# A change to a kernel

A Trainium2 kernel in raw Bass. Each change is traced through the code before it is run; then its result is given, and at the end why.

## The inputs

From the reference program:

~~~python
D_MODEL = 1024
BATCH = 1
SEQ = 512
DEPTH = 1
GRID_W = 64
CTX_LEN = 256
MIX_W = D_MODEL
NA_HEADS = 8
NA_HEAD_DIM = 64
NA_W = NA_HEADS * NA_HEAD_DIM
NA_KH = 8
NA_KW = 16
SGU_GROUPS = 8
SGU_W = MIX_W - NA_W
SGU_GROUP_DIM = SGU_W // SGU_GROUPS
SGU_CHUNK = 128
IN_COLS = 3 * NA_W + 2 * SGU_W
N_GROUPS = 4
EXPERTS_PER_GROUP = 4
N_EXPERTS = N_GROUPS * EXPERTS_PER_GROUP
TOP_K = 2
D_EXPERT = D_MODEL // 2
N_MOD = 6
EPS = 1e-6
DEPTH_2 = 2
D_MIX = D_MODEL
D_CONV = D_MIX // 4
D_LRU = D_MIX // 4
D_ATTN = D_MIX // 2
CONV_KERNEL = 31
LRU_HEADS = 4
LRU_HEAD_DIM = D_LRU // LRU_HEADS
LRU_CONV = 4
LRU_C = 8.0
HEAD_DIM = 64
N_Q_HEADS = D_ATTN // HEAD_DIM
N_KV_HEADS = 2
GQA_REP = N_Q_HEADS // N_KV_HEADS
KV_DIM = N_KV_HEADS * HEAD_DIM
WINDOW = 128
BLOCK = 128
REL_BUCKETS = 32
REL_MAX_DIST = 128
D_FF = 2816
ALPHA = (2.0 * DEPTH_2) ** 0.25
BETA = (8.0 * DEPTH_2) ** -0.25
LN_EPS = 1e-5
D_IN = 2 * D_CONV + 2 * D_LRU + D_ATTN + 2 * KV_DIM
def setup_inputs(seed=0):
    out = dict(first_inputs(seed))
    for name, value in second_inputs(seed + 1).items():
        if name != "x":
            out[name + "_2"] = value
    return out
def setup_inputs(seed=0):
    import zlib
    import numpy as np
    out = dict(_drawn_inputs(seed))
    spreads = {}
    factors = {'q_gain': 8.0,
     'k_gain': 8.0,
     'rpb': 8.0,
     'sgu_ln': 200.0,
     'sgu_b': 200.0,
     'out_gain': 16.587,
     'rg_b': 200.0,
     're_b': 200.0,
     'conv_dw_b_2': 8.0,
     'conv_ln_g_2': 3.138,
     'conv_ln_b_2': 8.0,
     'lru_conv_b_2': 3.857,
     'lru_ba_2': 64.0,
     'lru_bx_2': 31.638,
     'attn_sinks_2': 23.436,
     'rg_w': 2.889,
     're_w': 3.533,
     'w1': 2.746,
     'rel_bias_2': 2.782}
    for name, (base, spread) in spreads.items():
        noise = np.random.default_rng([zlib.crc32(name.encode()), seed]).standard_normal(out[name].shape)
        drawn = base * np.exp(spread * noise) if base else spread * noise
        out[name] = __import__('jax').numpy.asarray(drawn.astype(out[name].dtype))
    for name, factor in factors.items():
        out[name] = (out[name] * factor).astype(out[name].dtype)
    return out
~~~

## The kernel

This version passes the check below. Parts that the changes do not touch are left out, as marked.

~~~python
import concourse.bass as bass
from concourse import mybir
from contextlib import ExitStack
import numpy as np
import math
f32 = mybir.dt.float32
f32r = mybir.dt.float32r
ALU = mybir.AluOpType
ACT = mybir.ActivationFunctionType
AX = mybir.AxisListType
ds = bass.ds
P = 128
SEQ = 512
D = 1024
KC = D // P
TB = SEQ // P
HALF = 512
# ... lines 18 to 33 left out
BAND = 2 * P
NEG = -1e30
# ... lines 36 to 38 left out
CTX = 256
CB_ = CTX // P
EPS = 1e-6
NCOL = 5
NB_ROWS = 8
# ... lines 44 to 47 left out
WCOLS = 32
QCOLS = 16
SKEW = (NDR + 1) * RP
WIN = NB_ROWS * WCOLS
W_FROM = [0, 8, 24, 32]
W_KIND = [0, 1, 1, 2]
GROUPS, EPG, EXPERTS = 4, 4, 16
D_EXP = 512
MAX_BLOCKS = 23
N_WIN = 4 * 7
AW = 512
AN = D // AW
N_FIRST = N_WIN + 8
class Tile:
    def __init__(self, at, pairs=0):
        self.at, self.pairs, self.slot = at, pairs, at % 2
# ... lines 64 to 67 left out
class DistanceRows:
    def __init__(self, nc, room, sem, A, PS):
        self.nc, self.A, self.PS = nc, A, PS
# ... lines 71 to 73 left out
        self.loaded, self.product, self.ready, self.stored = [sem("dist_" + n) for n in ("loaded", "product", "ready", "stored")]
# ... lines 75 to 78 left out
    def stores(self, sp):
        sp.wait_ge(self.ready, 1)
        for h in range(QH):
            sp.dma_start(self.rows[h:h + 1, :, :], self.by_dist[h:h + 1, :].unsqueeze(1).to_broadcast([1, P, DIST])).then_inc(self.stored, 16)
# ... lines 83 to 93 left out
def shared(nc, ctx):
    S = Shared()
    sb = lambda n, shape, dt=f32: ctx.enter_context(nc.sbuf_tensor(n, shape, dt))
    sem = lambda n: ctx.enter_context(nc.semaphore(n))
    S.xtok = sb("xtok", [P, TB, D])
    S.xT_hi = sb("xT_hi", [P, KC, SEQ], f32r)
    S.xT_lo = sb("xT_lo", [P, KC, SEQ], f32r)
    S.raw = sb("w_raw", [P, 2, D])
    S.whi = sb("w_part_hi", [P, 2, D], f32r)
    S.wlo = sb("w_part_lo", [P, 2, D], f32r)
    S.ident = sb("identity", [P, P])
    S.PS = ctx.enter_context(nc.psum_tensor("PS", [P, 8, 512], f32))
    S.w_loaded = [sem("w_loaded0"), sem("w_loaded1")]
    S.w_hi, S.w_lo, S.w_used = sem("w_hi_ready"), sem("w_lo_ready"), sem("w_used")
    return S
def first_block(nc, ctx0, S, A, stop=None):
    xtok, xT_hi, xT_lo, raw, whi, wlo, ident, PS = S.xtok, S.xT_hi, S.xT_lo, S.raw, S.whi, S.wlo, S.ident, S.PS
# ... lines 111 to 113 left out
    def sem(n):
        own_sems.append(nc.alloc_semaphore(n))
        return own_sems[-1]
    def sb(c, n, shape, dt=f32):
        return c.enter_context(nc.sbuf_tensor(n, shape, dt))
# ... lines 119 to 136 left out
    ga_row = sb(ctx, "ga_row", [P, D])
# ... lines 138 to 145 left out
    ys = nc.dram_tensor("expert_rows", [MAX_BLOCKS * P, D], f32, kind="Internal").ap()
    xs_rows = nc.dram_tensor("slot_rows", [(MAX_BLOCKS + 1) * P, D], f32, kind="Internal").ap()
    s_in, s_c, s_cb, s_scb = sem("x_loaded"), sem("c_loaded"), sem("c_silu"), sem("c_bcast")
    s_aw = [sem(f"ada_w{k}") for k in range(5)]
    s_brow, s_x = sem("ada_bias_rows"), sem("x_in")
    s_mtr = sem("ada_tr")
    s_mm, s_mod, s_bias = sem("ada_mm"), sem("ada_out"), sem("ada_bias")
    s_rt, s_rpb, s_rpr, s_rps = sem("ssum_root"), sem("rpb_in"), sem("rpb_rows_sem"), sem("rpb_pad")
# ... lines 154 to 161 left out
    shf_new, scf_new, gf_new = [sb(ada, n, [P, D]) for n in ("shf_new", "scf_new", "gf_new")]
    late_rows = nc.dram_tensor("late_rows", [3, D], f32, kind="Internal").ap()
    s_late, s_late_out = sem("late_rows_ready"), sem("late_rows_stored")
    two_rows = sb(ada, "two_rows", [2, 2, AW])
    turns = [("f", 0, 0), ("f", 1, 1), ("r", 3, shf_new), ("r", 4, scf_new), ("r", 5, gf_new), ("r", 2, ga_row)]
    with nc.Block() as block:
        @block.sync
        def _(sp):
            sp.dma_start(c2[:, :, :], A["cT"]).then_inc(s_c, 16)
            for n, (_, sec, _) in enumerate(turns):
                for h in range(AN):
                    i = AN * n + h
                    if i == 2:
                        for _, bsec, row in turns[2:]:
                            sp.dma_start(row[:, :], A["b_ada"][0, bsec * D:(bsec + 1) * D].partition_broadcast(P)).then_inc(s_brow, 16)
                    if i == 4:
                        sp.dma_start(xtok[:, :, :], A["x"][0].rearrange("(b p) d -> p b d", p=P)).then_inc(s_x, 16)
                    if i >= AR:
                        sp.wait_ge(s_mm, i - AR + 1)
                    sp.dma_start(wada[:, i % AR, :, :], A["w_ada"][0, :, sec * D + h * AW:sec * D + (h + 1) * AW].rearrange("(k p) n -> p k n", p=P)).then_inc(s_aw[i % AR], 16)
        @block.gpsimd
        def _(pool):
            nc.gpsimd.memset(rpad[:, :], 0.0)
            nc.gpsimd.memset(eps6[:, :], EPS)
            pool.drain().then_inc(s_rps, 1)
        @block.scalar
        def _(act):
# ... lines 189 to 199 left out
            nc.scalar.activation(ssum[:, 0:TB], ssum[:, 0:TB], ACT.Sqrt, bias=eps6[:, 0:1], scale=1.0 / D).then_inc(s_rt, 1)
# ... lines 201 to 209 left out
        def _(dve):
            dve.wait_ge(s_cb, 1)
            nc.vector.tensor_copy(scb[:, :, :], sc2[:, :, 0:1].to_broadcast([P, KC, P])).then_inc(s_scb, 1)
            for n, (kind, sec, dst) in enumerate(turns):
                for h in range(AN):
# ... lines 215 to 226 left out
                    if 0 < i <= 2 * AN:
# ... lines 228 to 230 left out
                        nc.vector.tensor_tensor(modT[:, k // AN, at, :], PS[:, 4 + k, 0:2 * AW // P].rearrange("p (c v) -> p c v", v=2),
                                                b_adaT[:, k // AN, at].unsqueeze(2).to_broadcast([P, AW // P, 2]), ALU.add)
# ... lines 233 to 267 left out
    vs = sb(keep, "vs_tok", [P, TB, HALF])
    NK = SEQ + CTX
# ... lines 270 to 274 left out
    sqb = sb(proj, "square_buf", [P, TB, HALF])
    hsum = sb(proj, "head_sums", [P, 3, TB * 8])
    ln_row = sb(proj, "sgu_ln_row", [P, HALF])
    nbt = sb(proj, "nb_bias", [P, 8, 3 * WIN])
    nbm = sb(proj, "nb_mask", [P, 3, WCOLS])
    s_tab, s_vst, s_skew = sem("nb_table"), sem("v_stored"), sem("rows_skewed")
    xn = nbt[:, :, :].rearrange("p h n -> p (h n)").rearrange("p (b n) -> p b n", n=D)
    hcT = ExitStack()
    hc_hi = sb(hcT, "hc_hi", [P, KC, CTX], f32r)
    hc_lo = sb(hcT, "hc_lo", [P, KC, CTX], f32r)
    HC = (hc_hi, hc_lo)
    def chunk(i):
        kc, of_ctx = i % KC, i // KC
        src = PS[:, 4 + kc // 2, kc % 2 * CTX:(kc % 2 + 1) * CTX] if of_ctx else PS[:, kc, :]
# ... lines 289 to 291 left out
        src, b, s, (hi, _), full = chunk(i)
# ... lines 293 to 307 left out
    tr1, hi1, rd1, evac1 = sem("h_tr"), sem("h_hi"), sem("h_ready"), sem("proj_evac")
    nv, nr, lnv = sem("head_sq"), sem("head_root"), sem("vs_norm")
    cols = [0, 1, 2, 3, 4, 1, 2]
    s_nxb = sem("x_normed")
    s_ctx, s_row, s_cr, s_nx = sem("ctx_loaded"), sem("proj_rows"), sem("ctx_root"), sem("ctx_normed")
    with nc.Block() as block:
        @block.sync
        def _(sp):
            w_in_tile = lambda n: load_tile(sp, Tile(n), A["w_in"][0, n % 4 * 2 * P:(n % 4 + 1) * 2 * P, cols[n // 4] * HALF:(cols[n // 4] + 1) * HALF].rearrange("(k p) n -> p k n", p=P))
            w_in_tile(0)
            w_in_tile(1)
            sp.dma_start(xn[:, TB:, :], A["ctx"][0].rearrange("(b p) d -> p b d", p=P)).then_inc(s_ctx, 16)
            sp.dma_start(ln_row[:, :], A["sgu_ln"][0].partition_broadcast(P)).then_inc(s_row, 16)
            sp.dma_start(qk_gain[:, :], A["qk_gainT"]).then_inc(s_row, 16)
            for n in range(2, N_WIN):
                w_in_tile(n)
        @block.gpsimd
        def _(pool):
# ... lines 326 to 331 left out
            for h in range(8):
                for kind, off in enumerate((0, -8, -16)):
                    skew = bass.AP(skewed.tensor, h * (P + 1) * SKEW + 7 * RP + GRID - 1 + off, [[SKEW, P], [RP, NB_ROWS], [1, WCOLS]])
                    pool.dma_start(nbt[:, h, kind * WIN:(kind + 1) * WIN].rearrange("p (k c) -> p k c", c=WCOLS), skew).then_inc(s_tab, 16)
# ... lines 336 to 338 left out
            for h in range(8):
                t = nbt[:, h, :].rearrange("p (v k c) -> p v k c", v=3, c=WCOLS)
                nc.gpsimd.tensor_tensor(t, t, nbm[:, :, :].unsqueeze(2).to_broadcast([P, 3, NB_ROWS, WCOLS]), ALU.add)
# ... lines 342 to 375 left out
        def _(act):
# ... lines 377 to 385 left out
            nc.scalar.activation(ssum[:, TB:TB + CB_], ssum[:, TB:TB + CB_], ACT.Sqrt, bias=eps6[:, 0:1], scale=1.0 / D).then_inc(s_cr, 1)
            dst = [(q_tok[:, :, :], ACT.Copy), (k_tok[:, 0:TB, :], ACT.Copy), (v_tok[:, 0:TB, :], ACT.Copy), (ug[:, :, :], ACT.Gelu_apprx_tanh),
                   (vs[:, :, :], ACT.Gelu_apprx_tanh), (k_tok[:, TB:, :], ACT.Copy), (v_tok[:, TB:, :], ACT.Copy)]
# ... lines 389 to 409 left out
        def _(dve):
# ... lines 411 to 428 left out
            def head_norm(step, src, nb, r):
                s3 = src.rearrange("p b (h d) -> p (b h) d", d=HD)
                q3 = sqb[:, 0:nb, :].rearrange("p b (h d) -> p (b h) d", d=HD)
                if step == 0:
                    V.tensor_tensor(sqb[:, 0:nb, :], src, src, ALU.mult)
                    dve.drain()
                if step == 1:
                    V.tensor_reduce(hsum[:, r, 0:8 * nb], q3, AX.X, ALU.add).then_inc(nv, 1)
# ... lines 437 to 440 left out
                if step == 3:
                    V.tensor_tensor(s3, s3, hsum[:, r, 0:8 * nb].unsqueeze(2).to_broadcast([P, 8 * nb, HD]), ALU.mult)
            def vs_norm(step):
                if step == 0:
                    for b in range(TB):
                        V.bn_stats(sqb[:, 0, 6 * b:6 * b + 6], vs[:, b, :])
                    dve.drain()
                if step == 1:
                    for b in range(TB):
                        V.bn_aggr(sqb[:, 1, 2 * b:2 * b + 2], sqb[:, 0, 6 * b:6 * b + 6])
                    dve.drain()
                    V.tensor_copy(ssum[:, 0:TB], sqb[:, 1, 0:2 * TB].rearrange("p (b v) -> p b v", v=2)[:, :, 1]).then_inc(lnv, 1)
                if step == 2:
# ... lines 454 to 456 left out
                    for b in range(TB):
                        V.tensor_scalar(vs[:, b, :], vs[:, b, :], sqb[:, 1, 2 * b:2 * b + 1], ssum[:, b:b + 1], ALU.subtract, ALU.mult)
                if step == 3:
                    dve.drain()
                    V.tensor_tensor(vs[:, :, :], vs[:, :, :], ln_row[:, :].unsqueeze(1).to_broadcast([P, TB, HALF]), ALU.mult)
# ... lines 462 to 466 left out
                        split_lo(Tile(n))
                    if n == 3:
                        for i in range(KC, 2 * KC):
                            modulate_dve(dve, i)
                    if g >= 1 and kp == 0:
                        dve.wait_ge(evac1, g)
                    if g == 1:
                        head_norm(kp, q_tok[:, :, :], TB, 0)
                    if g == 2:
                        head_norm(kp, k_tok[:, 0:TB, :], TB, 1)
                    if g == 5:
                        vs_norm(kp)
                    if g == 6:
                        head_norm(kp, k_tok[:, TB:, :], CB_, 2)
    hcT.close()
    table = ctx.enter_context(ExitStack())
    att = ExitStack()
    q_parts, q_own = (t[:, :, :].rearrange("p k n -> p (k n)").rearrange("p (h n) -> p h n", n=SEQ) for t in (xT_hi, xT_lo))
    k_lo = sb(att, "k_lo1", [P, 4, NK], f32r)
    wsT = sb(att, "sgu_wT", [P, 8, P])
    bsT = sb(att, "sgu_bT", [P, 8])
# ... lines 488 to 493 stand in the diff
    s_vw = sem("v_windows")
    tq, ev_a, ev_v, sg, so = sem("qk_tr"), sem("qk_hi"), sem("qk_lo"), sem("sgu_mm"), sem("sgu_out")
    s_w, s_own = sem("sgu_w_loaded"), sem("own_parts")
    sgr = sem("sgu_ss")
    with nc.Block() as block:
        @block.sync
        def _(sp):
            sp.dma_start(wsT[:, :, :], A["sgu_wT"]).then_inc(s_w, 16)
            sp.dma_start(bsT[:, :], A["sgu_bT"]).then_inc(s_w, 16)
            for b in range(TB):
                for j in range(2):
                    src = bass.AP(v_rows.tensor, (4 * j * GRID + W_FROM[b]) * HALF, [[GRID * HALF, 4], [HALF, WCOLS], [1, HALF]])
                    sp.dma_start(v_win[b][:, j * HALF:(j + 1) * HALF], src).then_inc(s_vw, 16)
            sp.wait_ge(s_vw, 16 * 2 * TB)
        @block.tensor
        def _(pe):
            for c in range(4):
                for b in range(TB):
                    last = nc.tensor.transpose(by_column(PS[:, c, :])[:, 2 * b:2 * b + 2], q_tok[:, b, c * P:(c + 1) * P], ident[:, :])
                last.then_inc(tq, 1)
                for b in range(TB):
# ... lines 515 to 525 left out
            for h in range(8):
                last = nc.tensor.matmul(PS[:, 4 + h // 2, (h % 2) * 256:(h % 2 + 1) * 256].rearrange("p (b d) -> p b d", d=HD), wsT[:, h, :], vs[:, :, h * HD:(h + 1) * HD], start=True, stop=True, skip_group_check=True)
                last.then_inc(sg, 1)
        @block.scalar
        def _(act):
            for c in range(4):
                act.wait_ge(tq, 2 * c + 1)
                for p in range(2):
                    last = nc.scalar.activation(q_parts[own[p], 2 * c + p, :], PS[own[p], c, :], ACT.Copy, scale=qk_gain[own[p], 0:1])
                last.then_inc(ev_a, 1)
                act.wait_ge(tq, 2 * c + 2)
                for p in range(2):
                    nc.scalar.activation(k_hi[own[1 - p], 2 * c + p, 0:SEQ], PS[own[p], 4 + c, :], ACT.Copy)
                    last = nc.scalar.activation(k_hi[own[p], 2 * c + p, 0:SEQ], PS[own[p], 4 + c, :], ACT.Copy)
                last.then_inc(ev_a, 1)
            for c in range(4):
                act.wait_ge(tq, 8 + c + 1)
                for p in range(2):
                    last = nc.scalar.activation(k_hi[own[p], 2 * c + p, SEQ:], PS[own[p], c, 0:CTX], ACT.Copy)
                last.then_inc(ev_a, 1)
            act.wait_ge(so, 8)
            for b in range(TB):
                nc.scalar.activation(vs[:, b, :], ug[:, b, :], ACT.Square, accum_out=ssum[:, b:b + 1])
            act.drain()
# ... lines 550 to 555 stand in the diff
                pool.wait_ge(ev_a, 2 * c + 1)
                for p in range(2):
                    nc.gpsimd.tensor_copy(q_own[own[p], 2 * c + p, :], q_parts[own[p], 2 * c + p, :])
            for c in range(4):
                pool.wait_ge(ev_a, 8 + c + 1)
                for p in range(2):
                    nc.gpsimd.tensor_copy(k_hi[own[1 - p], 2 * c + p, SEQ:], k_hi[own[p], 2 * c + p, SEQ:])
        @block.vector
        def _(dve):
            V = nc.vector
            for c in range(4):
                dve.wait_ge(ev_a, 2 * c + 1)
                for p in range(2):
                    h = 2 * c + p
                    last = V.scalar_tensor_tensor(q_parts[own[1 - p], h, :], PS[own[p], c, :], qk_gain[own[p], 0:1], q_parts[own[p], h, :].bitcast(f32), ALU.mult, ALU.subtract)
                last.then_inc(ev_v, 1)
                dve.wait_ge(ev_a, 2 * c + 2)
                for p in range(2):
                    last = V.tensor_tensor(k_lo[own[p], c, 0:SEQ], PS[own[p], 4 + c, :], k_hi[own[p], 2 * c + p, 0:SEQ].bitcast(f32), ALU.subtract)
                last.then_inc(ev_v, 1)
            for c in range(4):
                dve.wait_ge(ev_a, 8 + c + 1)
                for p in range(2):
                    V.tensor_tensor(k_lo[own[p], c, SEQ:], PS[own[p], c, 0:CTX], k_hi[own[p], 2 * c + p, SEQ:].bitcast(f32), ALU.subtract)
# ... lines 580 to 582 left out
                nc.vector.scalar_tensor_tensor(u, PS[:, 4 + h // 2, (h % 2) * 256:(h % 2 + 1) * 256].rearrange("p (b d) -> p b d", d=HD), bsT[:, h:h + 1], u, ALU.add, ALU.mult).then_inc(so, 1)
            dve.wait_ge(sgr, 1)
            nc.vector.reciprocal(ssum[:, 0:TB], ssum[:, 0:TB])
            dve.drain()
            for b in range(TB):
                nc.vector.tensor_scalar(ug[:, b, :], ug[:, b, :], ssum[:, b:b + 1], None, ALU.mult)
    PAIRS_ = 2 * 8
    prob = k_tok[:, 0:4, :].rearrange("p (s i) n -> p s i n", i=2)
    pT = sqb[:, :, :].rearrange("p (s i) (j q) -> p s i j q", i=2, q=P)
    ona = q_tok
    a_sc, a_mx, a_pr, a_tr, a_pt, a_ptv, a_o, a_oo = [sem("na_" + n) for n in ("scores", "max", "probs", "ptr", "pt", "pt_v", "o", "out")]
    s_z, s_zd = sem("zeros_set"), sem("rows_cleared")
    MIN_BLOCKS = EXPERTS
    S.distance_rows = DistanceRows(nc, raw, sem, A, PS)
    with nc.Block() as block:
        @block.gpsimd
        def _(pool):
            nc.gpsimd.memset(vs[:, 0:2, :], 0.0).then_inc(s_z, 1)
        @block.sync
        def _(sp):
            S.distance_rows.loads(sp)
            sp.wait_ge(s_z, 1)
            sp.dma_start(ys[MIN_BLOCKS * P:, :].rearrange("(j p) d -> p j d", p=P),
                         vs[:, 0:2, :].rearrange("p a n -> p (a n)").unsqueeze(1).to_broadcast([P, MAX_BLOCKS - MIN_BLOCKS, D])).then_inc(s_zd, 16)
            sp.dma_start(xs_rows.rearrange("(j p) d -> p j d", p=P),
                         vs[:, 0:2, :].rearrange("p a n -> p (a n)").unsqueeze(1).to_broadcast([P, MAX_BLOCKS + 1, D])).then_inc(s_zd, 16)
            S.distance_rows.stores(sp)
            sp.wait_ge(s_zd, 32)
        @block.tensor
        def _(pe):
            def scores(u):
                h = u // 2
                if u >= 2:
                    pe.wait_ge(a_mx, u - 1)
                for i in range(2):
                    b, bank = u % 2 * 2 + i, u % 2 * 2 + i
                    for part, keys in ((q_parts, k_hi[:, h, :]), (q_own, k_lo[:, h // 2, :])):
                        q = part[:, h, b * P:(b + 1) * P]
                        window = keys[:, 0:SEQ].rearrange("p (r c) -> p r c", c=GRID)[:, :, W_FROM[b]:W_FROM[b] + WCOLS]
                        nc.tensor.matmul(PS[:, bank, 0:WIN].rearrange("p (r c) -> p r c", c=WCOLS), q, window, start=part is q_parts, stop=False, skip_group_check=True)
                        last = nc.tensor.matmul(PS[:, bank, WIN:], q, keys[:, SEQ:], start=False, stop=part is q_own, skip_group_check=True)
                last.then_inc(a_sc, 1)
            def outputs(u):
                h = u // 2
                pe.wait_ge(a_pt, u + 1)
                pe.wait_ge(a_ptv, u + 1)
                if u >= 2:
                    pe.wait_ge(a_oo, u - 1)
                for i in range(2):
                    b = u % 2 * 2 + i
                    heads = slice(h // 2 * P, (h // 2 + 1) * P)
                    for j in range(4):
# ... lines 635 to 639 left out
            for u in range(PAIRS_):
# ... lines 641 to 646 left out
                for i in range(2):
                    for j in range(4):
                        last = nc.tensor.transpose(PS[:, 4 + i, j * P:(j + 1) * P], prob[:, u % 2, i, j * P:(j + 1) * P], ident[:, :])
# ... lines 650 to 654 left out
        def _(act):
            def exps(u):
                act.wait_ge(a_mx, u + 1)
                for i in range(2):
                    last = nc.scalar.activation(prob[:, u % 2, i, :], prob[:, u % 2, i, :], ACT.Exp, bias=nmx[:, u % 2 * 2 + i:u % 2 * 2 + i + 1], accum_out=dn[:, u % 4, i:i + 1])
                last.then_inc(a_pr, 1)
            exps(0)
            for u in range(PAIRS_):
                if u + 1 < PAIRS_:
                    exps(u + 1)
                act.wait_ge(a_tr, u + 1)
                if u >= 2:
                    act.wait_ge(a_o, u - 1)
                nc.scalar.activation(pT[:, u % 2, 0, :, :].rearrange("p j q -> p (j q)"), PS[:, 4, :], ACT.Copy).then_inc(a_pt, 1)
        @block.vector
        def _(dve):
            V = nc.vector
            S.distance_rows.vector(dve)
            def maxima(u):
                h = u // 2
                dve.wait_ge(a_sc, u + 1)
                if u >= 2:
# ... lines 677 to 688 stand in the diff
                dve.wait_ge(a_pr, u + 1)
                V.reciprocal(dn[:, u % 4, :], dn[:, u % 4, :])
                dve.drain()
            def finish(u):
                h = u // 2
                dve.wait_ge(a_o, u + 1)
                at = u % 2 * 2
                V.tensor_tensor(ona[:, at:at + 2, h * HD:(h + 1) * HD], PS[:, 6 + u % 2, 0:2 * P].rearrange("p (b d) -> p b d", d=P)[:, :, h % 2 * HD:(h % 2 + 1) * HD],
                                dn[:, u % 4, :].unsqueeze(2).to_broadcast([P, 2, HD]), ALU.mult).then_inc(a_oo, 1)
            maxima(0)
            for u in range(PAIRS_):
                if u + 1 < PAIRS_:
                    maxima(u + 1)
                evacuate(u)
                if u >= 1:
                    finish(u - 1)
            finish(PAIRS_ - 1)
    s_sr, tr5, hi5, rd5 = [sem("mrg_" + n) for n in ("root", "tr", "hi", "ready")]
    s_n = sem("mrg_norm")
    with nc.Block() as block:
        @block.sync
        def _(sp):
            for n in range(8):
                half, kp = n // 4, n % 4
                load_tile(sp, Tile(N_WIN + n), A["w_out"][0, kp * 2 * P:(kp + 1) * 2 * P, half * HALF:(half + 1) * HALF].rearrange("(k p) n -> p k n", p=P))
        @block.scalar
        def _(act):
            for b in range(TB):
                nc.scalar.activation(vs[:, b, :], ona[:, b, :], ACT.Square, accum_out=ssum[:, b:b + 1])
            act.drain()
            nc.scalar.activation(ssum[:, 0:TB], ssum[:, 0:TB], ACT.Sqrt, bias=eps6[:, 0:1], scale=1.0 / HALF).then_inc(s_sr, 1)
            split_hi(Tile(N_WIN))
            split_hi(Tile(N_WIN + 1))
            for i in range(KC):
                kc = (i + 4) % KC
                act.wait_ge(tr5, i + 1)
                if i >= 2:
                    act.wait_ge(rd5, i - 1)
                nc.scalar.activation(tmp[:, i % 2, :], PS[:, kc, :], ACT.Copy, scale=out_gT[:, kc:kc + 1])
                nc.scalar.activation(xT_hi[:, kc, :], PS[:, kc, :], ACT.Copy, scale=out_gT[:, kc:kc + 1]).then_inc(hi5, 1)
            for n in range(2, 8):
                split_hi(Tile(N_WIN + n))
        @block.vector
        def _(dve):
            V = nc.vector
# ... lines 734 to 760 left out
        def _(pe):
            for i in range(KC):
                kc = (i + 4) % KC
                src = ug if kc >= 4 else ona
                if i == 4:
                    pe.wait_ge(s_n, 1)
                for b in range(TB):
                    to = PS[:, kc, b * P:(b + 1) * P] if kc >= 4 else PS[:, kc, :].rearrange("p (r b c) -> p b r c", b=TB, r=NB_ROWS)[:, b]
                    last = nc.tensor.transpose(to, src[:, b, (kc % 4) * P:(kc % 4 + 1) * P], ident[:, :])
                last.then_inc(tr5, 1)
            pe.wait_ge(rd5, KC)
            for n in range(8):
                half, kp = n // 4, n % 4
                t = Tile(N_WIN + n)
                pe.wait_ge(w_lo, t.plus(1))
                for kk in range(2):
                    kc = 2 * kp + kk
                    for b in range(TB):
                        last = product(PS[:, 4 * half + b, :], XT, (slice(None), kc, slice(b * P, (b + 1) * P)), W, (slice(None), t.slot, slice(kk * HALF, (kk + 1) * HALF)), kc == 0, kc == KC - 1)
                last.then_inc(w_used, 1)
    att.close()
# ... lines 782 to 788 left out
    hf = sb(moe, "h_ffn", [P, TB, D])
# ... lines 790 to 792 left out
    gf_row = sb(moe, "gf_row", [P, D])
    plan = sb(moe, "plan", [P, 32], mybir.dt.int32)
    RAW, PART, FIRST, NT = 12, 6, 8, 12
    raw_more = sb(moe, "expert_w_raw", [P, RAW - 2, D])
    e_ld = [sem(f"ex_loaded{k}") for k in range(RAW)]
# ... lines 798 to 803 left out
    def load_down(sp, s, e, k):
        src = A["w2"][0, e, k * P:(k + 1) * P, :].rearrange("a (k p) n -> p (a k) n", p=P)
        sp.dma_start(e_raw(s).rearrange("p (a n) -> p a n", n=D), src).then_inc(e_ld[s % RAW], 16)
    rt = ExitStack()
    shf_row, scf_row = sb(rt, "shf_row", [P, D]), sb(rt, "scf_row", [P, D])
    late_loaded, gf_loaded = sem("late_rows_loaded"), sem("gf_row_loaded")
# ... lines 810 to 812 left out
    lower = sb(rt, "before", [P, P])
# ... lines 814 to 824 left out
    q_ld, q_ss, q_n, q_tr, q_ev, q_lg, q_e1, q_e2, q_m, q_rk, q_x, q_ev_v = [sem("rt_" + n) for n in ("loaded", "root", "norm", "tr", "evac", "logits", "exp1", "exp2", "mask", "rank", "in", "evac_v")]
    with nc.Block() as block:
        @block.sync
        def _(sp):
            for k, row in enumerate((shf_row, scf_row)):
                sp.dma_start(row[:, :], late_rows[k, :].partition_broadcast(P)).then_inc(late_loaded, 16)
            for d, n in ((rw[:, :, :], "router_w"), (lower[:, :], "before"), (first4[:, :], "first4"), (jrow[:, :], "jrow")):
                sp.dma_start(d, A[n]).then_inc(q_ld, 16)
            sp.dma_start(rb[:, 0:4], A["rg_b"][0].partition_broadcast(P)).then_inc(q_ld, 16)
            sp.dma_start(gf_row[:, :], late_rows[2, :].partition_broadcast(P)).then_inc(gf_loaded, 16)
            sp.dma_start(rb[:, 4:20], A["re_b"][0].rearrange("g e -> (g e)").partition_broadcast(P)).then_inc(q_ld, 16)
            for n in range(FIRST):
                load_up(sp, n, slice(0, 1), n)
            for n in range(RAW - FIRST):
                load_up(sp, FIRST + n, slice(1, 2), n)
        @block.gpsimd
        def _(pool):
            nc.gpsimd.memset(ones[:, :], 1.0)
            nc.gpsimd.memset(r16[:, 5, 0, :], 1.0)
            pool.drain().then_inc(q_x, 1)
        @block.scalar
        def _(act):
            for b in range(TB):
                nc.scalar.activation(hfT[:, 2 * b:2 * b + 2, :].rearrange("p a n -> p (a n)"), xtok[:, b, :], ACT.Square, accum_out=ssum[:, b:b + 1])
            act.drain()
            nc.scalar.activation(ssum[:, 0:TB], ssum[:, 0:TB], ACT.Sqrt, bias=eps6[:, 0:1], scale=1.0 / D).then_inc(q_ss, 1)
            for kc in range(0, KC, 2):
                act.wait_ge(q_tr, kc + 1)
                nc.scalar.activation(hfT[:, kc, :], PS[:, kc, :], ACT.Copy).then_inc(q_ev, 1)
            act.wait_ge(q_e1, 1)
            nc.scalar.activation(r4[:, 1, :, :], r4[:, 0, :, :], ACT.Exp).then_inc(q_e2, 1)
            act.wait_ge(q_e1, 2)
            nc.scalar.activation(r1[:, 6, :], r1[:, 5, :], ACT.Exp).then_inc(q_e2, 1)
# ... lines 858 to 881 left out
        def _(dve):
# ... lines 883 to 903 left out
            TT(lg[:, :, :], PS[:, 0:TB, 0:20], rb[:, :].unsqueeze(1).to_broadcast([P, TB, 20]), ALU.add)
            dr()
            b4 = lambda a: a.unsqueeze(2).to_broadcast([P, TB, 4])
            def first_max(src, top, hot, t):
                V.tensor_reduce(top, src, AX.X, ALU.max)
# ... lines 909 to 911 left out
                TT(t, t, first4[:, :].unsqueeze(1).to_broadcast([P, TB, 4]), ALU.mult)
                dr()
                V.tensor_reduce(r1[:, 11, :], t, AX.X, ALU.max)
# ... lines 915 to 920 left out
            for g in range(GROUPS):
                hot_g = r4[:, 2, :, g:g + 1].to_broadcast([P, TB, 4])
# ... lines 923 to 928 left out
            TS(r4[:, 5, :, :], r4[:, 4, :, :], NEG, None, ALU.mult)
# ... lines 930 to 935 left out
            for k, hot_e in ((0, 4), (1, 6)):
                for g in range(GROUPS):
                    TT(r16[:, k, :, 4 * g:4 * g + 4], r4[:, hot_e, :, :], r4[:, 2, :, g:g + 1].to_broadcast([P, TB, 4]), ALU.mult)
# ... lines 939 to 942 left out
            V.tensor_reduce(r1[:, 7, :], r4[:, 1, :, :], AX.X, ALU.add)
# ... lines 944 to 956 left out
            TT(r16[:, 3, :, :], PS[:, 4:8, 0:16], cnt[:, 8, :].unsqueeze(1).to_broadcast([P, TB, 16]), ALU.add)
# ... lines 958 to 970 left out
            TT(r16[:, 4, :, :], r16[:, 4, :, :], cnt[:, 7, :].unsqueeze(1).to_broadcast([P, TB, 16]), ALU.mult)
# ... lines 972 to 974 left out
            for k in range(2):
                TT(r16[:, 4, :, :], r16[:, 3, :, :], r16[:, k, :, :], ALU.mult)
                dr()
                V.tensor_reduce(slots[:, k, :], r16[:, 4, :, :], AX.X, ALU.add)
                dr()
            V.tensor_copy(slot_i[:, :, :], slots[:, :, :])
            TT(bj[:, :, :], cnt[:, 5, :].unsqueeze(1).to_broadcast([P, 24, 16]), jmore[:, 0, :].unsqueeze(2).to_broadcast([P, 24, 16]), ALU.is_le)
            dr()
            V.tensor_reduce(bjf[:, 0:24], bj[:, :, :], AX.X, ALU.add)
# ... lines 984 to 996 left out
    flat_hi, flat_lo = (t[:, :, :].rearrange("p k n -> p (k n)").rearrange("p (s n) -> p s n", n=D) for t in (xT_hi, xT_lo))
# ... lines 998 to 1002 left out
    xs_tok = sb(ex, "slot_tokens", [P, D])
# ... lines 1004 to 1009 left out
    yb = sb(ex, "y_buf", [P, D])
    XS, HT = (xs_hi, xs_lo), (hT_hi, hT_lo)
    e_hi, e_lo_v, e_lo_p, e_used, e_sc, e_xs, e_xt, e_xh, e_xl, e_sl, e_hd, e_tr, e_hh, e_hl, e_y, e_st, e_all = [
        sem("ex_" + n) for n in ("hi", "lo_vector", "lo_gpsimd", "used", "rows_scattered", "rows_loaded", "rows_tr", "rows_hi", "rows_lo", "silu", "hid", "tr",
# ... lines 1014 to 1032 left out
    def tail(engine):
        near, last = [engine.value_load(plan[0:1, at:at + 1], min_val=EXPERTS - 2, max_val=MAX_BLOCKS) for at in (26, 25)]
# ... lines 1035 to 1040 left out
    with nc.Block() as block:
        @block.sync
        def _(sp):
            def rows(j):
                sp.dma_start(xs_tok[:, :], xs_rows[ds(j * P, P), :]).then_inc(e_xs, 16)
            n_blocks = sp.value_load(plan[0:1, 24:25], min_val=EXPERTS, max_val=MAX_BLOCKS)
# ... lines 1047 to 1076 left out
        def _(pool):
            for k in range(2):
                for b in range(TB):
                    nc.gpsimd.indirect_dma_start(out=xs_rows[:, :], out_offset=bass.IndirectOffsetOnAxis(ap=slot_i[:, k, b:b + 1], axis=0), in_=hf[:, b, :], in_offset=None).then_inc(e_sc, 16)
            n_blocks = pool.value_load(plan[0:1, 24:25], min_val=EXPERTS, max_val=MAX_BLOCKS)
            Near, Last, before_last = tail(pool)
            for n in P_FIRST:
                expert_lo(pool.wait_ge, nc.gpsimd.tensor_tensor, At(0, n), e_lo_p)
            with pool.Fori(1, n_blocks) as j:
                for n in P_TILES:
                    expert_lo(pool.wait_ge, nc.gpsimd.tensor_tensor, At(j, n), e_lo_p)
            expert_lo(pool.wait_ge, nc.gpsimd.tensor_tensor, Last(2), e_lo_p)
        @block.tensor
        def _(pe):
# ... lines 1091 to 1111 left out
            n_blocks = pe.value_load(plan[0:1, 24:25], min_val=EXPERTS, max_val=MAX_BLOCKS)
# ... lines 1113 to 1139 left out
        def _(act):
# ... lines 1141 to 1161 left out
            n_blocks = act.value_load(plan[0:1, 24:25], min_val=EXPERTS, max_val=MAX_BLOCKS)
# ... lines 1163 to 1198 left out
        def _(dve):
# ... lines 1200 to 1215 left out
            n_blocks = dve.value_load(plan[0:1, 24:25], min_val=EXPERTS, max_val=MAX_BLOCKS)
# ... lines 1217 to 1247 left out
    yA = sb(fn, "y_first", [P, TB, D])
    yB = sb(fn, "y_second", [P, TB, D])
    s_first = sem("first_scaled")
    s_ga = [sem(f"y_rows{b}") for b in range(TB)]
    with nc.Block() as block:
        @block.gpsimd
        def _(pool):
            pool.wait_ge(e_all, 1)
            for b in range(TB):
                for k, d in ((0, yA), (1, yB)):
                    nc.gpsimd.indirect_dma_start(out=d[:, b, :], out_offset=None, in_=ys[:, :], in_offset=bass.IndirectOffsetOnAxis(ap=slot_i[:, k, b:b + 1], axis=0)).then_inc(s_ga[b], 16)
        @block.vector
        def _(dve):
            V = nc.vector
            for b in range(TB):
                dve.wait_ge(s_first, b + 1)
                V.scalar_tensor_tensor(yB[:, b, :], yB[:, b, :], gates[:, 1, b:b + 1], yA[:, b, :], ALU.mult, ALU.add)
                dve.drain()
                V.tensor_tensor(yB[:, b, :], yB[:, b, :], gf_row[:, :], ALU.mult)
                dve.drain()
                V.tensor_tensor(xtok[:, b, :], xtok[:, b, :], yB[:, b, :], ALU.add)
        @block.scalar
        def _(act):
            for b in range(TB):
                act.wait_ge(s_ga[b], 32)
                nc.scalar.activation(yA[:, b, :], yA[:, b, :], ACT.Copy, scale=gates[:, 0, b:b + 1]).then_inc(s_first, 1)
# ... lines 1274 to 1278 left out
def second_block(nc, ctx, T0, S, A):
    xtok, xT_hi, xT_lo, raw, whi, wlo, ident, PS = S.xtok, S.xT_hi, S.xT_lo, S.raw, S.whi, S.wlo, S.ident, S.PS
    w_loaded, w_hi, w_lo, w_used = S.w_loaded, S.w_hi, S.w_lo, S.w_used
    def sem(n):
        return ctx.enter_context(nc.semaphore(n))
    def sb(c, n, shape, dt=f32):
        return c.enter_context(nc.sbuf_tensor(n, shape, dt))
# ... lines 1286 to 1302 left out
    g_row = sb(ctx, "ln_g_row", [P, D])
    b_row = sb(ctx, "ln_b_row", [P, D])
# ... lines 1305 to 1363 left out
    F = {n: sem(f"ffn_{n}") for n in (
        "tr_done", "hi_ready", "xT_ready", "silu_done", "sum_done", "h_hi_ready", "h_ready", "rows_done", "var_ready", "rstd_ready", "shift_ready")}
    ln_loaded = sem("ln_loaded")
    rows_loaded = sem("rows_loaded")
    odd_normalised = sem("odd_normalised")
    residual_ready = sem("residual_ready")
    with nc.Block() as block:
        @block.gpsimd
        def _(pool):
            nc.gpsimd.memset(eps[:, :], LN_EPS)
# ... lines 1374 to 1503 left out
                def _(pool):
                    if j == 1:
                        residual_affine(pool, 3 * l + 2, f["tr_done"], KC * (v + 1))
                        pool.wait_ge(rows_loaded, 96 * (l + 1))
                        pool.wait_ge(odd_normalised, 2 * l + 1)
                        affine(nc.gpsimd, 1)
# ... lines 1510 to 1543 left out
    M = {n: sem(f"mix_{n}") for n in (
# ... lines 1545 to 1552 left out
        def _(pool):
            nc.gpsimd.memset(ones_ch[:, :], 1.0 / 256.0)
    def mixer(l, T, T_next):
# ... lines 1556 to 1559 left out
        with ExitStack() as c:
# ... lines 1561 to 1580 left out
            prob = sb(c, "probs", [P, 2, TB, BAND])
# ... lines 1582 to 1593 left out
                def _(sp):
                    load_tile(sp, T(2), mix_src(l, 2))
                    load_tile(sp, T(3), mix_src(l, 3))
                    sp.dma_start(small[:, :, 0:42], A["mix_small_2"][l]).then_inc(m["small_loaded"], 16)
                    sp.dma_start(sink_l[:, :], A["attn_sinks_2"][l, :].partition_broadcast(P)).then_inc(m["small_loaded"], 16)
                    sp.dma_start(bias_tab[:, :, :], S.distance_rows.table()).then_inc(m["table_in"], 16)
                    sp.wait_ge(m["pads_set"], l + 1)
                    for ch in range(2):
                        for hh in range(2):
                            for dst, src in ((gate_a, "lru_wa_2"), (gate_x, "lru_wx_2")):
                                sp.dma_start(dst[hh * HD:(hh + 1) * HD, ch, hh * HD:(hh + 1) * HD], A[src][l, 2 * ch + hh]).then_inc(m["gates_loaded"], 16)
                    sp.dma_start(g_row[:, :], A["ln_g_2"][l, 0, :].partition_broadcast(P)).then_inc(rows_loaded, 16)
                    sp.dma_start(b_row[:, :], A["ln_b_2"][l, 0, :].partition_broadcast(P)).then_inc(rows_loaded, 16)
                    for n in range(4, N_MIN):
                        load_tile(sp, T(n), mix_src(l, n))
                @block.gpsimd
                def _(pool):
                    nc.gpsimd.memset(gate_a[:, :, :], 0.0)
                    nc.gpsimd.memset(gate_x[:, :, :], 0.0)
                    nc.gpsimd.memset(glu[:, :, 0:CONV_K - 1], 0.0)
                    nc.gpsimd.memset(xb[:, :, 0:LRU_K - 1], 0.0)
                    pool.drain().then_inc(m["pads_set"], 1)
                    residual_affine(pool, 3 * l + 1, m["tr_done"], KC * (l + 1))
                    for k, (first, _, acc, _, _) in enumerate(PRODUCTS):
                        if not first:
                            pool.wait_ge(m["tap_made"], len(PRODUCTS) * l + k + 1)
                            nc.gpsimd.tensor_tensor(acc[:, :, :], acc[:, :, :], (sq, r_g)[k % 2][:, :, :], ALU.add)
                        pool.drain().then_inc(m["tap_added"], 1)
# ... lines 1622 to 1764 left out
            with nc.Block() as block:
                @block.sync
                def _(sp):
                    ahead_out.load(sp)
                @block.gpsimd
                def _(pool):
                    pool.wait_ge(m["tanh_out"], l + 1)
                    nc.gpsimd.tensor_tensor(xc[:, :, :], xc[:, :, :], i_g[:, :, :], ALU.mult)
                    pool.drain()
                    nc.gpsimd.tensor_scalar(i_g[:, :, :], th[:, :, :], 1.0, None, ALU.add).then_inc(m["divisor"], 1)
                @block.tensor
                def _(pe):
# ... lines 1777 to 1786 left out
                    def prob_transposes(u):
# ... lines 1788 to 1793 left out
                        for j in range(2):
                            for b in range(1 - j, TB):
                                last = nc.tensor.transpose(PS[:, 4 + j, b * P:(b + 1) * P], prob[:, u % 2, b, j * P:(j + 1) * P], ident[:, :])
# ... lines 1797 to 1832 left out
                def _(act):
# ... lines 1834 to 1842 left out
                    for u in range(QH + 1):
                        if u < QH:
                            act.wait_ge(m["max_out"], U + u + 1)
                            nc.scalar.activation(esink[:, u % 4, :], smax[:, u % 2, :], ACT.Exp)
                            for b in range(TB):
                                k0 = P if b == 0 else 0
                                last = nc.scalar.activation(prob[:, u % 2, b, k0:], prob[:, u % 2, b, k0:], ACT.Exp, bias=nmax[:, u % 2, b:b + 1], accum_out=dsum[:, u % 4, b:b + 1])
# ... lines 1850 to 1867 left out
                def _(dve):
                    V = nc.vector
                    def maxima(u):
                        sc = PS[:, 2 * (u % 2):2 * (u % 2) + 2, :].rearrange("q a (b k) -> q (a b) k", k=BAND)
                        pr, mx = prob[:, u % 2], smax[:, u % 2]
# ... lines 1873 to 1876 left out
                        V.tensor_tensor(pr[:, 1:, :], sc[:, 1:, :], bias_tab[:, u:u + 1, :].to_broadcast([P, TB - 1, BAND]), ALU.add)
                        dve.drain().then_inc(m["scores_read"], 1)
                        V.tensor_reduce(mx[:, 0:1], pr[:, 0, P:], AX.X, ALU.max)
                        V.tensor_reduce(mx[:, 1:], pr[:, 1:, :], AX.X, ALU.max)
                        dve.drain()
                        V.tensor_scalar(nmax[:, u % 2, :], mx, sink_l[:, u:u + 1], -1.0, ALU.max, ALU.mult)
                        dve.drain()
                        V.tensor_scalar(mx, nmax[:, u % 2, :], sink_l[:, u:u + 1], None, ALU.add)
# ... lines 1885 to 1892 left out
                    def normalised(u):
                        dve.wait_ge(m["o_done"], U + u + 1)
                        h = u // 2 + 4 * (u % 2)
                        V.tensor_tensor(o_tok[:, :, h * HD:(h + 1) * HD], PS[:, 6 + u % 2, 0:TB * HD].rearrange("q (b d) -> q b d", d=HD),
                                        dsum[:, u % 4, :].unsqueeze(2).to_broadcast([P, TB, HD]), ALU.mult).then_inc(m["o_out"], 1)
# ... lines 1898 to 1933 left out
                def _(sp):
                    for n in range(2, N_MOUT):
                        load_tile(sp, T(N_MIN + n), mout_src(l, n))
                    ahead.load(sp)
                @block.scalar
                def _(act):
                    for kc in range(4):
                        act.wait_ge(m["otr_done"], l * 4 + kc + 1)
                        nc.scalar.activation(xT_hi[:, 4 + kc, :], PS[:, 4 + kc, :], ACT.Copy).then_inc(m["y_hi"], 1)
                    for n in range(2, N_MOUT):
                        split_hi(T(N_MIN + n))
                        if n == 2:
                            act.wait_ge(m["norm_out"], l + 1)
                            for ch in range(2):
                                nc.scalar.activation(sq[:, ch, :], conv[:, ch, :], ACT.Silu, bias=small[:, ch, CNB:CNB + 1], scale=small[:, ch, CG:CG + 1])
                            act.drain()
                            nc.scalar.activation(xT_hi[:, 0:2, :], sq[:, :, :], ACT.Copy).then_inc(m["silu_out"], 1)
                    ahead.hi(0)
                    layer_norm_act(act, m, l, normalise_act)
# ... lines 1953 to 2001 left out
    def residual_affine(pool, n_rows, read_sem, read_value):
        pool.wait_ge(rows_loaded, 32 * n_rows)
        pool.wait_ge(read_sem, read_value)
        row = lambda r: r[:, :].unsqueeze(1).to_broadcast([P, TB, D])
# ... lines 2006 to 2014 left out
def constants():
    i = np.arange(P)
    at = np.arange(3 * P)
# ... lines 2018 to 2025 left out
    return {
# ... lines 2027 to 2030 left out
        "nb_mask": np.ascontiguousarray(np.stack([np.where((kcol + f >= start) & (kcol + f < start + KW), 0, NEG) for start, f in starts], 1).astype(np.float32)),
        "distance_mask": np.ascontiguousarray(np.broadcast_to(np.where((back >= 0) & (back < P), 0, NEG).astype(np.float32), (QH, DIST))),
# ... lines 2033 to 2035 left out
def laid_out(inputs):
# ... lines 2037 to 2047 left out
    A["router_w"] = c(np.concatenate([g("rg_w")[0], g("re_w")[0].transpose(1, 0, 2).reshape(D, EXPERTS)], 1).reshape(KC, P, GROUPS + EXPERTS).transpose(1, 0, 2))
    A["lnT_2"] = c(np.stack([g("ln_g_2"), g("ln_b_2")], 2).reshape(LAYERS, 3, 2, KC, P).transpose(0, 4, 1, 2, 3))
    w = g("w_in_2")
    wq = w[:, :, 1024:1536].reshape(LAYERS, D, QH, HD)[:, :, PAIRS].reshape(LAYERS, D, QH * HD)
# ... lines 2052 to 2067 left out
            def _(sp):
                sp.dma_start(out[0].rearrange("(b p) d -> p b d", p=P), S.xtok[:, :, :]).then_inc(stored, 16)
                sp.wait_ge(stored, 16)
def kernel(**inputs):
# ... lines 2072 to 2078 left out
    out = nc.dram_tensor("out_x", (1, SEQ, D), f32, kind="ExternalOutput").ap()
    build(nc, A, out)
    return run(nc, [arrays], core_ids=[0]).results[0]["out_x"]
~~~

## The check

Each version is built for the chip and then run in the instruction-level simulator with its race detector on. The run must end, and the outputs must be finite and agree with the reference within bounds. A version can fail by a data race, a semaphore race, a deadlock, NaN or inf, wrong values, a read of memory that it has not written, or a refusal by the build. The simulator fills memory that was never written with NaN and refuses most reads of bytes that still belong to an earlier tile. The race detector takes semaphore waits and drains, with what follows from them, as order. Queue order serves between TensorE's matmuls and transposes, except in the row-tile case below; on another engine it does not order a compute instruction's write after an earlier compute instruction's read, whatever the distance. It also counts as data races, when nothing orders them, two engines on one PSUM bank and 32-partition quadrant, reads included; two matmuls from different row tiles of one tiling mode into one bank and quadrant; and two Pool instructions in which different Q7 cores both read or both write the same 16 partitions, the cores being counted from each operand's start partition. A wait on an engine's compute instruction covers its earlier compute instructions. Most reads of SBUF or PSUM bytes last written under another tensor's name are refused, padding included.

## Change 1, to the kernel above

~~~diff
--- before.py
+++ after.py
@@ -488,6 +488,7 @@
     mx = sb(att, "row_max1", [P, 4, 2])
     nmx = sb(att, "neg_max1", [P, 4])
     dn = sb(att, "row_sum1", [P, 4, 2])
+    zero = sb(att, "zero_column", [P, 1])
     own = [slice(0, HD), slice(HD, P)]
     by_column = lambda t: t.rearrange("p (b r c) -> p r b c", b=TB, r=NB_ROWS)
     v_win = [t[:, b, :].bitcast(f32) for t in (whi, wlo) for b in range(2)]
@@ -550,6 +551,7 @@
             nc.scalar.activation(ssum[:, 0:TB], ssum[:, 0:TB], ACT.Sqrt, bias=eps6[:, 0:1], scale=1.0 / HALF).then_inc(sgr, 1)
         @block.gpsimd
         def _(pool):
+            nc.gpsimd.memset(zero[:, :], 0.0)
             for h in range(8):
                 nc.gpsimd.memset(q_own[own[1 - h % 2], h, :].bitcast(f32), 0.0)
             for c in range(4):
@@ -677,12 +679,13 @@
                     dve.wait_ge(a_tr, u - 1)
                 for i in range(2):
                     b = u % 2 * 2 + i
-                    V.tensor_tensor(prob[:, u % 2, i, 0:WIN], PS[:, b, 0:WIN], nbt[:, h, W_KIND[b] * WIN:(W_KIND[b] + 1) * WIN], ALU.add)
-                    V.tensor_copy(prob[:, u % 2, i, WIN:], PS[:, b, WIN:])
+                    V.tensor_tensor_reduce(prob[:, u % 2, i, 0:WIN], PS[:, b, 0:WIN], nbt[:, h, W_KIND[b] * WIN:(W_KIND[b] + 1) * WIN], 1.0, NEG, ALU.add, ALU.max, mx[:, b, 0:1])
+                    V.tensor_tensor_reduce(prob[:, u % 2, i, WIN:], PS[:, b, WIN:], zero[:, 0:1].to_broadcast([P, CTX]), 1.0, NEG, ALU.add, ALU.max, mx[:, b, 1:2])
                 dve.drain()
-                V.tensor_reduce(mx[:, u % 4, :], prob[:, u % 2, :, :], AX.X, ALU.max)
-                dve.drain()
-                V.tensor_scalar(nmx[:, u % 2 * 2:u % 2 * 2 + 2], mx[:, u % 4, :], -1.0, None, ALU.mult).then_inc(a_mx, 1)
+                for i in range(2):
+                    b = u % 2 * 2 + i
+                    last = V.tensor_scalar(nmx[:, b:b + 1], mx[:, b, 0:1], mx[:, b, 1:2], -1.0, ALU.max, ALU.mult)
+                last.then_inc(a_mx, 1)
             def evacuate(u):
                 dve.wait_ge(a_tr, u + 1)
                 V.tensor_copy(pT[:, u % 2, 1, :, :].rearrange("p j q -> p (j q)"), PS[:, 5, :]).then_inc(a_ptv, 1)
~~~

### Trace

1. The diff, hunk by hunk.
- Hunk 1 adds the SBUF tensor `zero`, shape [128, 1] fp32, in the `att` stack.
- Hunk 2 adds `nc.gpsimd.memset(zero[:, :], 0.0)` as the first Pool instruction of the q/k transpose block, with no semaphore.
- Hunk 3, in `maxima(u)` of the attention block, replaces the add, the copy, `tensor_reduce`, one drain and one `tensor_scalar`. The new code has two `tensor_tensor_reduce` per `i` and two `tensor_scalar`. It touches `prob`, PS banks 0 to 3, `nbt`, `zero`, `mx[:, b, 0:2]`, `nmx[:, b]` and `a_mx`.

2. Is `zero` written under its own name before its first read? The memset writes all 128 × 1 elements. The first read is in `maxima(0)`, one `with nc.Block()` later. The tensor adds 4 bytes per partition, so no space sum is formed. `att.close()` comes after the merge block, so the tensor is alive for every read.

3. Is the Pool write ordered with the VectorE read? No semaphore joins them. The write is in the transpose block and the read is in the following block, so the order comes from the block boundary. The printed code shows that boundary carrying the same kind of edge. The memsets of `q_own[own[1 - h % 2], h, :]` sit right after the new line on the Pool queue. They are read in `scores(0)`, which has no wait, since `if u >= 2` guards `pe.wait_ge(a_mx, u - 1)`. The kernel passes with the race detector on, so the boundary orders that queue's instructions against the next block, and the new memset is on that queue.

4. Does the new memset collide with its Pool neighbours? The rule concerns two Pool instructions whose different Q7 cores touch the same memory in the same 16 partitions. `zero` starts at partition 0, so core k writes partitions 16k to 16k+15. The next memset (h = 0) writes `q_own[64:128, 0, :]`, which lies in `xT_lo`. These are different bytes, and no other Pool instruction in the printed lines names `zero`.

5. Shapes and operands. WIN = 8 × 32 = 256 and CTX = 256.
- First instruction: the output `prob[:, u % 2, i, 0:256]`, the input `PS[:, b, 0:256]` and the input `nbt[:, h, kind*256:(kind+1)*256]` are all [128, 256].
- Second instruction: the output `prob[..., 256:512]`, the input `PS[:, b, 256:512]` and `zero` broadcast to [128, 256].
- The Trainium skill, "PSUM — Partial Sum Buffer", allows a VectorE instruction at most one tensor input from PSUM. Each new instruction has one PSUM input and one SBUF input.
- The accumulator outputs `mx[:, b, 0:1]` and `mx[:, b, 1:2]` are fp32 [128, 1], so no narrow accumulation arises.
- The new `tensor_scalar` has one pointer scalar, `mx[:, b, 1:2]`, and the immediate −1.0. All operands start at partition 0.
- The Trainium skill does not say what the argument order of `tensor_tensor_reduce` is. The reading below takes 1.0 as scale, NEG as seed, add as the element operation and max as the reduction.

6. Indices by hand, with b = u % 2 × 2 + i.
- u = 0: b = 0, 1; h = 0; kinds 0, 1; writes `mx[:, 0]`, `mx[:, 1]`, `nmx[:, 0:2]`; `a_mx` becomes 1.
- u = 1: b = 2, 3; kinds 1, 2; writes `nmx[:, 2:4]`; `a_mx` becomes 2.
- u = 8: b = 0, 1; h = 4; `a_mx` becomes 9.
- u = 15: b = 2, 3; h = 7; `a_mx` becomes 16.

`mx` is [128, 4, 2] and b ≤ 3, so every access is in bounds. `exps(u)` reads `nmx[:, u % 2 * 2 + i]`, the column written for the same b.

7. Values. Each row of 512 scores now has a window maximum and a context maximum, and `nmx` is −max of the two. That equals the old maximum over 512 columns. The context scores are finite, so the seed −1e30 never wins. A masked window entry is near −1e30 and its exp is 0, as before. Adding 0.0 leaves the context scores unchanged, so `prob` holds the same numbers.

8. Is `mx` read after it is written? The four `tensor_tensor_reduce` are followed by `dve.drain()`, then by the `tensor_scalar` pair. The Trainium skill, "VectorE: DVE Perf Modes", warns that a [P, 1] statistic used as the next instruction's scalar is read stale without ordering, and that an accumulator output is a separate read step. The explicit drain stands between all four writers and both readers, and that closes the question.

9. The reuse distance of `mx` shrinks from four trips (`u % 4`) to two. Is the write in `maxima(u + 2)` ordered after the read in `maxima(u)`? Queue order does not serve on VectorE. The stream is `maxima(0)`, `maxima(1)`, `evacuate(0)`, `maxima(2)`.
- The read of `mx[:, 0]` ends `maxima(0)`.
- `maxima(1)` contains `dve.drain()`, and `evacuate(0)` ends in another, both before `maxima(2)` writes `mx[:, 0]`.
- For u = 13 to 15, the drain in `maxima(14)` does the same work.
- A second chain exists: `a_mx` ≥ u + 1 releases `scores(u + 2)`, and `dve.wait_ge(a_sc, u + 3)` precedes the write.

Within one call the four accumulator outputs are distinct elements.

10. The removed lines carried one drain and no semaphore wait. That drain separated `tensor_reduce` from `tensor_scalar`; the remaining drain now fills that role. Does `a_mx` still cover what its waiters need? The increment is on the second `tensor_scalar`, and a wait on it covers the first `tensor_scalar` and the four reducers. ScalarE's `act.wait_ge(a_mx, u + 1)` therefore sees `prob` and both `nmx` columns. TensorE's `pe.wait_ge(a_mx, u - 1)` overwrites banks b only after `maxima(u − 2)` has read them. There is one increment per call and 16 in total, so the counts are unchanged.

11. Is `nmx` overwritten while ScalarE still reads it? `maxima(2)` writes `nmx[:, 0:2]`, which `exps(0)` reads. `evacuate(0)` holds `dve.wait_ge(a_pr, 1)` before `maxima(2)`. `dve.wait_ge(a_tr, u - 1)` guards the `prob` slot against the transposes of trip u − 2. VectorE reads the same score banks, between the same waits, while ScalarE reads only bank 4.

12. Weighing. No fault follows from the printed lines: shapes agree, values match, semaphore counts hold, and the reuse of `mx` is closed by drains. The riskiest new access is the VectorE read of `zero`, written by Pool without a semaphore. It is closed by the `with nc.Block() as block:` boundary before the attention block. Next is the accumulator read, closed by `dve.drain()`. The residual risk is the undocumented form of `tensor_tensor_reduce` at build. The version is expected to pass.

Verdict before the run: it passes the check (chance of passing: 77 in 100).

### Result

The version failed with a data race.

~~~text
RaceCondition: Serialization hazard (Pool instruction with Q7 core 4 writing SBUF partitions 64-79 then Pool instruction with Q7 core 0 writing SBUF partitions 64-79): the earlier instruction is Pool instruction #50 and engine Pool is only synchronized with Pool instructions through #49 when the current instruction issues; two Q7 cores both reading, or both writing, the same 16 SBUF partitions at the same time can corrupt data and hang the Pool engine (seen on trn2 hardware). Make the Pool engine wait for the earlier instruction's completion before it issues the current one.
Earlier instruction:
I-1575 :  PL Memset out=[dt.float32@zero_column_set:[[1, 128], [1, 1]]] mode=Const constant=0 
Current instruction:
I-1576 :  PL Memset out=[dt.float32@xT_lo_set+262144:[[4096, 64], [1, 512]]] mode=Const constant=0 
~~~

## Trying a fix

The message names two Pool writes: the earlier is the new `zero` memset, whose core 4 writes partitions 64-79; the current is the h = 0 memset of `q_own[own[1], 0, :]` in `xT_lo`. Its operand starts at partition 64, so its core 0 writes 64-79. The hazard goes by partitions, not bytes, so different tensors do not help. The old memsets alternate between starts 64 and 0, each covering 64 partitions, so the same cores met the same partitions. The added 128-partition memset broke that, with no wait or drain behind it. A repair has to separate the pair or take `zero` off Pool. A Pool drain or two half memsets would also serve; VectorE is chosen because it alone reads `zero` and has no Q7 cores.

~~~diff
--- before.py
+++ after.py
@@ -552,5 +552,4 @@
         @block.gpsimd
         def _(pool):
-            nc.gpsimd.memset(zero[:, :], 0.0)
             for h in range(8):
                 nc.gpsimd.memset(q_own[own[1 - h % 2], h, :].bitcast(f32), 0.0)
@@ -566,4 +565,5 @@
         def _(dve):
             V = nc.vector
+            V.memset(zero[:, :], 0.0)
             for c in range(4):
                 dve.wait_ge(ev_a, 2 * c + 1)
~~~

The Pool stream of the transpose block returns to its passing form, so the reported pair is gone. VectorE writes all of `zero` one block before `maxima(0)` reads it, and the block boundary orders the two. No semaphore count or space total changes. What remains is the risk that the first fault hid one in `tensor_tensor_reduce`: its seed, its accumulator output or its broadcast input. The drains around `mx` make a race there unlikely. Chance of passing: 85 in 100.

The patched version passed the check.

The pass confirms that the reported hazard is gone and that the drains, seed and accumulator outputs in `maxima` satisfy the check; the patched version was not run on a chip. The patch cures the fault by taking the full-height write off the Pool queue. All of change 1 stays except the engine of that memset, at the cost of one more instruction on VectorE. The half memsets named before the run were not tried.

## Why change 1 failed

The deciding rule stands in the check's statement: two unsynchronised Pool instructions may not have different Q7 cores both write, or both read, the same 16 partitions, with the cores counted from each operand's start partition. Before the change every memset of the loop used cores 0-3 on one half of the partitions.

The message says the pattern can corrupt data and hang Pool on trn2 hardware. The Trainium skill, "GPSIMD Engine Reference", confirms that consecutive Pool instructions are no barrier between cores.

The trace in hindsight. Step 4 looked at the right pair and closed it wrongly. It restated the rule as cores that "touch the same memory in the same 16 partitions" and ended with "These are different bytes". The check's wording has no condition on bytes. The step counted cores for `zero` and wrote down `q_own[64:128, 0, :]`, but never counted cores for that operand, although its start partition was in plain view. Step 12 inherited the error: "No fault follows from the printed lines" is false, and it ranked the cross-block read of `zero` as the riskiest access. Steps 8 and 9, on the drains around `mx`, hold, and the patched version keeps the `maxima` lines as they were.

To carry over. When a change adds a Pool instruction, take each Pool instruction that no drain or wait separates from it, adjacent or not, and map cores to 16-partition groups from each operand's start partition. Compare writes with writes and reads with reads. Without such an order, a full-height write and a write starting at partition 64 are refused even when the tensors differ.
